# A change to a kernel

A Trainium2 kernel in raw Bass. Each change is traced through the code before it is run; then its result is given, and at the end why.

## The inputs

From the reference program:

~~~python
D_MODEL = 1024
BATCH = 1
SEQ = 128
DEPTH = 2
DEC_BATCH = 1
DEC_SEQ = 512
PAST_LEN = 128
GRID_W = 64
H_HGRN = 4
DK_HGRN = 64
DV_HGRN = 64
HGRN_CHUNK = 32
H_MLA = 8
Q_RANK = 384
KV_RANK = 256
D_NOPE = 64
D_ROPE = 32
D_V = 64
D_QK = D_NOPE + D_ROPE
ROPE_THETA = 10000.0
Q_BLOCK = 128
G_FNET = 4
C_FNET = 64
W_HGRN = H_HGRN * DV_HGRN
W_MLA = H_MLA * D_V
W_FNET = G_FNET * C_FNET
MIX_WIDTH = W_HGRN + W_MLA + W_FNET
IN_SIZES = (H_HGRN * DK_HGRN, H_HGRN * DK_HGRN, H_HGRN * DK_HGRN, W_HGRN, W_HGRN, Q_RANK, KV_RANK, D_ROPE, W_FNET)
IN_WIDTH = sum(IN_SIZES)
D_FF = 2816
N_MOD = 9
EPS = 1e-6
kernel_name = 'hybrid_hgrn2_mla_fnet_diffusion_step'
_drawn_inputs = setup_inputs
def setup_inputs(seed: int = 0) -> dict:
    key = jax.random.key(seed)
    ks = jax.random.split(key, 24)
    f32 = jnp.float32
    def nrm(k, shape, scale):
        return jax.random.normal(k, shape, f32) * scale
    def gain(k, shape):
        return 1.0 + 0.05 * jax.random.normal(k, shape, f32)
    return {
        'x_prompt': nrm(ks[0], (BATCH, SEQ, D_MODEL), 1.0),
        'x_sample': nrm(ks[1], (DEC_BATCH, DEC_SEQ, D_MODEL), 1.0),
        'cache_ckv': nrm(ks[2], (DEC_BATCH, DEPTH, PAST_LEN, KV_RANK), 1.0),
        'cache_krope': nrm(ks[3], (DEC_BATCH, DEPTH, PAST_LEN, D_ROPE), 1.0),
        'state_hgrn': nrm(ks[4], (DEC_BATCH, DEPTH, 2, H_HGRN, DK_HGRN, DV_HGRN), 0.5),
        'c': nrm(ks[5], (DEC_BATCH, D_MODEL), 1.0),
        'c_ctx': nrm(ks[6], (D_MODEL,), 1.0),
        'ada_w': nrm(ks[7], (DEPTH, D_MODEL, N_MOD * D_MODEL), 0.5 * D_MODEL ** -0.5),
        'ada_b': nrm(ks[8], (DEPTH, N_MOD * D_MODEL), 0.01),
        'norm_g': gain(ks[9], (DEPTH, 3, D_MODEL)),
        'ffn_w_gu': nrm(ks[10], (DEPTH, 2, D_MODEL, 2 * D_FF), D_MODEL ** -0.5),
        'ffn_w_down': nrm(ks[11], (DEPTH, 2, D_FF, D_MODEL), D_FF ** -0.5),
        'w_in': nrm(ks[12], (DEPTH, D_MODEL, IN_WIDTH), D_MODEL ** -0.5),
        'hgrn_lb': nrm(ks[13], (DEPTH, 2, H_HGRN * DK_HGRN), 0.5),
        'hgrn_norm_g': gain(ks[14], (DEPTH, DV_HGRN)),
        'mla_q_norm_g': gain(ks[15], (DEPTH, Q_RANK)),
        'mla_w_q_up': nrm(ks[16], (DEPTH, Q_RANK, H_MLA * D_QK), Q_RANK ** -0.5),
        'mla_kv_norm_g': gain(ks[17], (DEPTH, KV_RANK)),
        'mla_w_kv_up': nrm(ks[18], (DEPTH, KV_RANK, H_MLA * (D_NOPE + D_V)), KV_RANK ** -0.5),
        'mla_qk_norm_g': gain(ks[19], (DEPTH, 2, D_QK)),
        'mla_out_norm_g': gain(ks[20], (DEPTH, W_MLA)),
        'fnet_w': nrm(ks[21], (DEPTH, G_FNET, C_FNET, C_FNET), C_FNET ** -0.5),
        'fnet_norm_g': gain(ks[22], (DEPTH, W_FNET)),
        'w_out': nrm(ks[23], (DEPTH, MIX_WIDTH, D_MODEL), MIX_WIDTH ** -0.5),
    }
def setup_inputs(seed=0):
    import zlib
    import numpy as np
    out = dict(_drawn_inputs(seed))
    spreads = {}
    factors = {'cache_krope': 3.025,
     'state_hgrn': 8.0,
     'hgrn_norm_g': 8.0,
     'mla_q_norm_g': 8.0,
     'mla_qk_norm_g': 8.0,
     'mla_out_norm_g': 3.492,
     'fnet_norm_g': 5.395}
    for name, (base, spread) in spreads.items():
        noise = np.random.default_rng([zlib.crc32(name.encode()), seed]).standard_normal(out[name].shape)
        drawn = base * np.exp(spread * noise) if base else spread * noise
        out[name] = __import__('jax').numpy.asarray(drawn.astype(out[name].dtype))
    for name, factor in factors.items():
        out[name] = (out[name] * factor).astype(out[name].dtype)
    return out
~~~

## The kernel

This version passes the check below. Parts that the changes do not touch are left out, as marked.

~~~python
import numpy as np
import concourse.bass as bass
from concourse import mybir
from contextlib import ExitStack
P = 128
D_MODEL = 1024
KT = D_MODEL // P
LAT, CTX, PAST = 512, 128, 128
T = LAT + CTX
HT = T // 2
KEYS = T + PAST
HK = KEYS // 2
# ... lines 13 to 16 left out
N_MOD = 9
MT = N_MOD * KT
# ... lines 19 to 25 stand in the diff
             (1, 0): ((1, 4, (True, True)), (4, 5, (True, False)), (5, 6, (False, False))), (1, 1): ((0, 5, (False, False)),)}
ADA_COUNT = {(0, 0): -1, (0, 1): 7, (1, 0): 26, (1, 1): 0}
ADA_DOWN = 11
N_WIN = 9
N_QUP = 2
N_OUT = 4
H_MLA, D_NOPE, D_ROPE, D_V = 8, 64, 32, 64
D_QK = D_NOPE + D_ROPE
Q_RANK, KV_RANK = 384, 256
QT_, KVT = Q_RANK // P, KV_RANK // P
EPS = 1e-6
C = 64
NC_LAT, NC_CTX = LAT // C, CTX // C
NCH = NC_LAT + NC_CTX
NU = 2 * NCH
LEVELS = (1, 2, 4, 8, 16, 32)
N_FFN = sum(p + KT for p in FF_PARTS)
PER_LAYER = 2 * N_FFN + N_WIN + 1 + N_QUP + N_OUT
AT_FFN = (0, PER_LAYER - N_FFN)
AT_WIN = N_FFN
AT_OUT = AT_WIN + N_WIN + 1 + N_QUP
U_Q, U_F, U_V, U_GATE, U_CQ, U_CKV, U_KR, U_FN, N_U = 0, 2, 6, 8, 10, 13, 15, 16, 18
# ... lines 48 to 56 left out
    def __init__(self, sem, per, first=0):
        self.sem, self.per, self.first = sem, per, first
    def at(self, layer, k):
        return layer * self.per + (k + self.first)
def build(nc, xT, condT, cond_b, ada_p, ada_first, ada_second, ada_b, params, lb, gu_p, down_a, down_b, win_p, kv_p, q_p, out_p, fnet_w, ckvT, kropeT,
# ... lines 62 to 65 left out
    with ctx:
        def sem(name):
            return ctx.enter_context(nc.semaphore(name))
        def signal(name, per, first=0):
            return Signal(sem(name), per, first)
        def sb(name, shape, dt=fp32):
            return ctx.enter_context(nc.sbuf_tensor(name, shape, dt))
        X = sb("X", [P, KT, T])
        H_hi = sb("H_hi", [P, KT, T], fp32r)
        H_lo = sb("H_lo", [P, KT, T], fp32r)
        raw = [sb(f"raw{i}", [P, CHUNK]) for i in range(2)]
        W_hi = [sb(f"W_hi{i}", [P, CHUNK], fp32r) for i in range(2)]
        W_lo = [sb(f"W_lo{i}", [P, CHUNK], fp32r) for i in range(2)]
        ada_bt = sb("ada_bt", [P, 2 * (DEPTH * N_ADA + ADA_FIRST), 1])
        konst = sb("konst", [P, 5 * P])
        ones, pair_ones, ident = (konst[:, i * P:(i + 1) * P] for i in range(3))
# ... lines 82 to 85 left out
        gates = sb("gates", [P, 3, KT, 2])
        cond = sb("cond", [P, KT, 2])
        cond_f = sb("cond_f", [P, KT, 2])
# ... lines 89 to 97 left out
        ckvc = sb("ckvc", [P, KVT, PAST])
        krc = sb("krc", [P, PAST])
        fin_s = sb("fin_s", [P, 2, 2, C])
# ... lines 101 to 105 left out
        TB, KB = 4 * T, 4 * KEYS
        def at(name, offset, shape, dt=fp32):
            size = 4
            for n in shape[1:]:
                size *= n
            assert offset + size <= ROOM, (name, offset + size, ROOM)
            return nc.alloc_sbuf_tensor_at(name, shape, dt, offset=R0 + offset)
        first_raw = at("first_raw", 0, [P, PIECES_T + PIECES_V, D_MODEL])
# ... lines 114 to 123 left out
        U = at("U", 0, [P, N_U, T])
        E0 = N_U * TB
        dft_t = at("dft_t", E0, [P, 8 * LAT + 2 * P])
        Y = at("Y", E0 + 17408, [P, 5, 4 * P])
# ... lines 128 to 138 left out
        masks = at("masks", E0 + 12 * TB + 16 * NCH * C, [P, 7, C])
        rope_t = at("rope_t", E0 + 12 * TB + 16 * NCH * C + 28 * C, [P, 2 * LAT + P])
        cos, sin = rope_t[64:96, 0:LAT], rope_t[64:96, LAT:2 * LAT]
        turn = rope_t[0:D_QK, 2 * LAT:2 * LAT + P]
        Ktok = at("Ktok", U_F * TB, [P, 2 * NU, C])
# ... lines 144 to 160 stand in the diff
        qsq = at("qsq", E1, [D_QK, 2, T])
        qraw = at("qraw", E1 + 2 * TB, [D_QK, 2, T])
        qrs = at("qrs", E1 + 4 * TB, [D_QK, 1, T])
        E2 = 12 * KB + 8 * TB
# ... lines 165 to 167 left out
        osq = at("osq", 0, [P, 4, T])
        ors = at("ors", 4 * TB, [P, T])
        PS = ctx.enter_context(nc.psum_tensor("PS", [P, 8, 512], fp32))
        flat = PS[:, :, :].rearrange("p b n -> p (b n)")
        in_tiles = flat.rearrange("p (u c) -> p u c", c=P)
        landed = [signal(f"weights_landed{i}", 8 * PER_LAYER) for i in range(2)]
        hi_ready = signal("weights_hi_ready", PER_LAYER)
        split_ready = signal("weights_split", PER_LAYER)
        chunk_done = signal("chunk_multiplied", PER_LAYER, 2)
        emptied = signal("chunk_emptied", PER_LAYER, 2)
        const_landed = sem("const_landed")
        setup = signal("setup_step", 0)
        par_landed = signal("par_landed", 64)
        first_landed = [sem(f"first_ada_landed{i}") for i in range(PIECES_T + PIECES_V + 1)]
        first_sum = sem("first_ada_summed")
        cond_landed = signal("cond_landed", 16)
        cond_ready = signal("cond_silu", 1)
        tables_landed = signal("tables_landed", 32)
# ... lines 186 to 208 left out
        mixed = signal("mix_ready", KT)
        mix_hi = signal("mix_hi_ready", KT)
        mix_lo = signal("mix_lo_ready", KT)
# ... lines 212 to 225 left out
        hrs_ready = signal("hgrn_rsqrt", 1)
        csq_ready = signal("latent_squares", 1)
# ... lines 228 to 236 stand in the diff
            for what in ("proj", "copied", "squares", "sums", "rsqrt", "normed", "turned_mm", "turned"):
                heads[kind, what] = signal(f"{kind}_{what}", H_MLA)
        v_mm = signal("v_rows", 6)
        v_ready = signal("v_rows_copied", 6)
        UNITS = [(h, t) for h in range(H_MLA) for t in range(5)]
# ... lines 242 to 249 left out
        osq_ready = signal("mla_squares", 1)
        ostat_mm = signal("mla_sums", 1)
        ors_ready = signal("mla_rsqrt", 1)
# ... lines 253 to 256 left out
        def col(name, k=0):
            return par[:, PK[name][0] + k:PK[name][0] + k + 1]
        def halves(bank, n=HT, rows=slice(0, P)):
            return PS[rows, bank:bank + 2, 0:n]
        def two(ap, n=HT):
            return ap.rearrange("p (j n) -> p j n", n=n)
# ... lines 263 to 286 left out
        def _(sp):
# ... lines 288 to 297 stand in the diff
                sp.dma_start(raw[p][:, :], gu_p[p]).then_inc(landed[p].sem, 16)
            with sp.Fori(0, DEPTH) as l:
                def load_ffn(f, c):
                    for part, (size, down) in enumerate(zip(FF_PARTS, (down_a, down_b))):
# ... lines 302 to 332 left out
        def _(pool):
# ... lines 334 to 341 left out
            with pool.Fori(0, DEPTH) as l:
                for f in range(2):
# ... lines 344 to 349 left out
                    for part in range(2):
                        q0 = FF_PARTS[0] * part
                        for a, b, loads in ADA_LOADS[f, part]:
                            with pool.Fori(a, b) as i:
# ... lines 354 to 356 left out
                                    low(l, 2 * i + (f * FT + q0 + p), 2 * i + p, p)
# ... lines 358 to 363 stand in the diff
            def split_hi(l, c, p):
                act.wait_ge(landed[p].sem, landed[p].at(l, 8 * (c - p) + 16))
                act.wait_ge(chunk_done.sem, chunk_done.at(l, c - 1))
                act.activation(W_hi[p][:, :], raw[p][:, :], ACT.Copy).then_inc(hi_ready.sem, 1)
            def rsqrt(out, src, width):
                act.activation(out, src, ACT.Ln, bias=eps[0:out.shape[0], :], scale=1.0 / width)
                act.drain()
                return act.activation(out, out, ACT.Exp, scale=-0.5)
            def log_exp_tables():
                act.preload_act_table_set("natural_log_exp_and_others")
            act.sem_inc(f_lo.sem, 2)
            for dst, src in ((cond, condT), (lbt, lb), (konst, consts), (ada_bt, ada_b), (cond_bc, cond_b)):
                act.dma_start(dst[tuple(slice(None) for _ in dst.shape)], src).then_inc(const_landed, 16)
            act.dma_start(X[:, :, :], xT).then_inc(x_landed, 16)
            act.wait_ge(const_landed, 80)
            act.activation(cond_f[:, :, :], cond[:, :, :], ACT.Silu)
# ... lines 380 to 392 stand in the diff
                act.activation(sq2[:, p, :], X[:, bass.ds(k, 1), :].rearrange("p o t -> p (o t)"),
                               ACT.Square).then_inc(sq_ready.sem, 1)
            def norm(l, j):
                log_exp_tables()
                act.wait_ge(stat_mm.sem, stat_mm.at(l, j + 1))
                rsqrt(two(rsq[:, :]), halves(0), D_MODEL).then_inc(rs_ready.sem, 1)
# ... lines 399 to 428 left out
            with act.Fori(0, DEPTH) as l:
# ... lines 430 to 441 left out
                def empty_u(l, c, p, t):
                    act.wait_ge(chunk_done.sem, chunk_done.at(l, c + 1))
                    act.activation(U[:, bass.ds(t, 1), :].rearrange("p o (j n) -> p (o j) n", n=HT), halves(4 * p), ACT.Copy)
                    act.activation(U[:, bass.ds(t + 1, 1), :].rearrange("p o (j n) -> p (o j) n", n=HT), halves(4 * p + 2),
                                   ACT.Copy).then_inc(emptied.sem, 1)
# ... lines 447 to 453 left out
                for g in range(2):
                    act.wait_ge(spec_mm.sem, spec_mm.at(l, g + 1))
                    act.activation(spec[:, g, 0:LAT], PS[:, 5 + g, :], ACT.Copy)
                    act.activation(spec[:, g, LAT:T], PS[:, 7, g * P:(g + 1) * P], ACT.Copy).then_inc(spec_ready.sem, 1)
                for g in range(2):
# ... lines 459 to 464 stand in the diff
                to_hi(l, fmix, 6, 2)
                act.wait_ge(mix_lo.sem, mix_lo.at(l, 2))
                for t in (U_Q, U_GATE):
                    act.activation(U[:, t:t + 2, :], U[:, t:t + 2, :], ACT.Silu)
                act.activation(KP[:, :, :, :].rearrange("p d a t -> p (d a) t"), U[:, U_F:U_F + 4, :], ACT.Sigmoid, scale=-1.0)
                act.drain()
                act.activation(U[:, U_F:U_F + 4, :], U[:, U_F:U_F + 4, :], ACT.Sigmoid).then_inc(gates_ready.sem, 1)
# ... lines 472 to 477 stand in the diff
                act.wait_ge(kt_mm.sem, kt_mm.at(l, 1))
                act.activation(Ktok[:, :, :].rearrange("p u v -> p (u v)"), flat[:, 0:2 * NU * C],
# ... lines 480 to 502 stand in the diff
                        act.wait_ge(sg["copied"].sem, sg["copied"].at(l, h + 1))
                        act.activation(ksq[:, h % 2, :], kraw[:, h % 2, :], ACT.Square).then_inc(sg["squares"].sem, 1)
                    else:
                        act.wait_ge(sg["proj"].sem, sg["proj"].at(l, h + 1))
                        src = halves(2 * (h % 2), rows=slice(0, D_QK))
                        if h >= 2:
                            act.wait_ge(heads["q", "normed"].sem, heads["q", "normed"].at(l, h - 1))
                        act.activation(two(qraw[:, h % 2, :]), src, ACT.Copy).then_inc(sg["copied"].sem, 1)
                        act.activation(two(qsq[:, h % 2, :]), src, ACT.Square).then_inc(sg["squares"].sem, 1)
                def head_rsqrt(l, kind, h):
                    n = HK if kind == "k" else HT
                    out = krs[:, h % 2, :] if kind == "k" else qrs[:, 0, :]
                    act.wait_ge(heads[kind, "sums"].sem, heads[kind, "sums"].at(l, h + 1))
# ... lines 516 to 518 left out
                    rsqrt(two(out, n), halves(4, n, slice(0, D_QK)), D_QK).then_inc(heads[kind, "rsqrt"].sem, 1)
                for h in range(H_MLA + 1):
                    if h < H_MLA:
                        squares(l, "k", h)
# ... lines 523 to 528 stand in the diff
                        squares(l, "q", h)
                    if h >= 1:
                        head_rsqrt(l, "q", h - 1)
                    if h == 5:
                        split_hi(l, AT_OUT, 0)
# ... lines 534 to 541 left out
                def copy_pt(l, u):
# ... lines 543 to 546 left out
                    act.activation(probs_t[:, u % 2, 0:w], flat[:, 2048:2048 + w], ACT.Copy).then_inc(pt_ready.sem, 1)
# ... lines 548 to 550 left out
                    if u < len(UNITS):
                        exp(l, u)
# ... lines 553 to 559 stand in the diff
                        split_hi(l, 2 * i + (AT_OUT + p + 1), 1 - p)
                        for t in range(2):
                            square_x(l, 1, 2 * i + (AT_OUT + p + 1), 4 * i + (2 * p + t), t)
                norm(l, 2)
                act.wait_ge(cond_landed.sem, cond_landed.at(l, 16))
                act.activation(cond_bc[:, :, :], cond_bc[:, :, :], ACT.Silu).then_inc(cond_ready.sem, 1)
                ffn(l, 1, AT_FFN[1])
        @block.vector
        def _(dve):
            def split_lo(l, c, p):
                dve.wait_ge(hi_ready.sem, hi_ready.at(l, c + 1))
                dve.tensor_tensor(W_lo[p][:, :], raw[p][:, :], W_hi[p][:, :].bitcast(fp32),
                                  ALU.subtract).then_inc(split_ready.sem, 1)
            dve.sem_inc(chunk_done.sem, 2)
# ... lines 574 to 577 left out
            dve.drain()
            for i in range(2):
                done = dve.tensor_tensor(lbt[:, i, :], lbt[:, i, :], rest[:, 0, :], ALU.subtract)
            done.then_inc(setup.sem, 1)
            dve.wait_ge(setup.sem, 3)
            dve.tensor_tensor(lbt[:, 0, :], lbs[:, 0, :], lbs[:, 1, :], ALU.add)
            dve.drain()
            dve.reciprocal(lbt[:, 0, :], lbt[:, 0, :])
            dve.drain()
            dve.tensor_tensor(rest[:, 1, :], lbs[:, 0, :], lbt[:, 0, :], ALU.mult)
            dve.tensor_tensor(lbt[:, 1, :], lbs[:, 1, :], lbt[:, 0, :], ALU.mult)
            dve.memset(rest[:, 0, :], 1.0)
            dve.drain()
# ... lines 591 to 599 stand in the diff
            def chunk_sums():
                for t in range(2):
# ... lines 602 to 604 left out
            def add_bias(tile, count, src, bias_at):
                dve.tensor_tensor(mod[:, bass.ds(tile, count), :], src,
                                  ada_bt[:, bass.ds(bias_at, count), :].to_broadcast([P, count, 2]), ALU.add)
            for n in range(PIECES_V):
# ... lines 609 to 615 stand in the diff
            dve.memset(sum_x, 0.0)
            dve.drain()
            for k in range(KT):
                dve.wait_ge(sq_ready.sem, k + 1)
# ... lines 620 to 625 stand in the diff
            def add_squares(l, j, k, p):
                dve.wait_ge(sq_ready.sem, sq_ready.at(l, k + (j * KT + 1)))
                dve.tensor_tensor(sum_x, sum_x, sq2[:, p, :], ALU.add).then_inc(sq_used.sem, 1)
                dve.drain()
# ... lines 630 to 713 left out
            with dve.Fori(0, DEPTH) as l:
# ... lines 715 to 786 left out
                for r in range(NC_LAT - 1):
                    for a in range(2):
# ... lines 789 to 793 left out
                        if r == 1:
                            carry(0, a, last_c, fin_s[:, 0, a, :])
# ... lines 796 to 801 stand in the diff
                dve.drain()
# ... lines 803 to 825 stand in the diff
                    dve.wait_ge(heads["k", "proj"].sem, heads["k", "proj"].at(l, h + 1))
                    dve.tensor_copy(two(kraw[0:D_NOPE, h % 2, :], HK), halves(2 * (h % 2), HK, slice(0, D_NOPE)))\
                       .then_inc(heads["k", "copied"].sem, 1)
                def norm_head(l, kind, h):
                    dve.wait_ge(heads[kind, "rsqrt"].sem, heads[kind, "rsqrt"].at(l, h + 1))
# ... lines 831 to 912 left out
        def _(pe):
            def mm(out, lhs, rhs, start, stop):
                return nc.tensor.matmul(out, lhs, rhs, start=start, stop=stop)
# ... lines 916 to 929 left out
            def begin(l, c):
                pe.wait_ge(split_ready.sem, split_ready.at(l, c + 1))
                pe.wait_ge(emptied.sem, emptied.at(l, c - 1))
            def weights(p, off, step=0):
                return lambda k: (W_hi[p][:, off + k * step:off + k * step + P], W_lo[p][:, off + k * step:off + k * step + P])
            def h_tile(k, j):
                return H_hi[:, k, j * HT:(j + 1) * HT], H_lo[:, k, j * HT:(j + 1) * HT]
# ... lines 937 to 940 left out
            def two_tiles(p):
                split_product(outs(4 * p), weights(p, 0, 2 * P), h_tile, KT)
                return split_product(outs(4 * p + 2), weights(p, P, 2 * P), h_tile, KT)
            def sums(bank, stat, src, n=HT):
                for j in range(2):
                    for k, s in enumerate(src):
                        last = mm(PS[0:stat.shape[1], bank + j, 0:n], stat, s[:, j * n:(j + 1) * n], k == 0, k == len(src) - 1)
                return last
# ... lines 949 to 964 stand in the diff
                first_chunk(l, 2 * f, c)
                begin(l, c + 1)
                two_tiles(1).then_inc(chunk_done.sem, 1)
                for n, part in enumerate(FF_PARTS):
                    with pe.Fori(1 - n, part // 2) as i:
                        for p in range(2):
                            begin(l, 2 * i + (c + p))
                            two_tiles(p).then_inc(chunk_done.sem, 1)
                    done += part
                    c += part
                    with pe.Fori(0, KT // 2) as i:
                        for p in range(2):
                            begin(l, 2 * i + (c + p))
                            pe.wait_ge(f_lo.sem, f_lo.at(l, f * FT + done - 2))
                            split_product(outs(4 * p), weights(p, 0, P), f_tile, part,
                                          before=(part - 2, f_lo.sem, f_lo.at(l, f * FT + done)))\
# ... lines 981 to 987 stand in the diff
                    last = mm(PS[:, 7, 2 * n:2 * n + 2], first_raw[:, n, k * P:(k + 1) * P], cond_f[:, k, :],
                              k == 0, k == KT - 1)
            last.then_inc(first_sum, 1)
            with pe.Fori(0, DEPTH) as l:
# ... lines 992 to 996 left out
                two_tiles(1).then_inc(chunk_done.sem, 1)
                with pe.Fori(1, 4) as i:
                    for p in range(2):
                        begin(l, 2 * i + (AT_WIN + p))
                        two_tiles(p).then_inc(chunk_done.sem, 1)
                begin(l, AT_WIN + 8)
                two_tiles(0).then_inc(chunk_done.sem, 1)
# ... lines 1004 to 1011 left out
                for g in range(2):
# ... lines 1013 to 1017 left out
                    for s in range(2):
                        o = 8 * LAT + s * P
                        last = mm(PS[:, 7, g * P:(g + 1) * P], Y[:, 4, 2 * P * g + P * s:2 * P * g + P * (s + 1)],
# ... lines 1021 to 1024 left out
                for g in range(2):
                    pe.wait_ge(spec_ready.sem, spec_ready.at(l, g + 1))
                    for j in range(2):
                        last = mm(PS[:, 2 * g + j, 0:HT], fw_t[:, g, :], spec[:, g, j * HT:(j + 1) * HT], True, True)
                    last.then_inc(fn_mm.sem, 1)
                pe.wait_ge(fsq_ready.sem, fsq_ready.at(l, 1))
                sums(4, ones, [fsq[:, g, :] for g in range(2)]).then_inc(fstat_mm.sem, 1)
                def turn_units(src, n):
                    hold()
                    for r, units in alternate(n):
                        rows = slice(C * r, C * r + C)
                        for u in units:
                            last = mm(flat[rows, u * C:(u + 1) * C], src[rows, u * C:(u + 1) * C], ident[rows, rows],
                                      True, True)
# ... lines 1039 to 1048 stand in the diff
                    for r, units in alternate(NU):
                        rows = slice(C * r, C * r + C)
                        for u in units:
                            if li == 0:
# ... lines 1053 to 1057 left out
                            last = mm(flat[rows, o:o + C], keys, queries, True, True)
                    last.then_inc(lev_mm.sem, 1)
# ... lines 1060 to 1064 left out
                for r, units in alternate(2 * NU):
                    rows = slice(C * r, C * r + C)
                    for u in units:
                        last = mm(flat[rows, u * C:(u + 1) * C], Ktok[rows, u, :], Vtok[rows, u % NU, :], True, True)
# ... lines 1069 to 1071 left out
                for r, units in alternate(NU):
                    rows = slice(C * r, C * r + C)
                    for u in units:
# ... lines 1075 to 1081 left out
                        for n, (w, x) in enumerate(parts):
                            last = mm(out, w, x, n == 0, n == len(parts) - 1)
                last.then_inc(o_mm.sem, 1)
                pe.wait_ge(hsq_ready.sem, hsq_ready.at(l, 1))
                for b in range(0, 2 * T, 512):
# ... lines 1087 to 1096 stand in the diff
                        pe.wait_ge(heads[kind, what].sem, heads[kind, what].at(l, h - 1))
                    if kind == "k":
                        last = split_product(outs(2 * (h % 2), HK), weights(1, P * h, H_MLA * P),
                                             lambda k, j: (ck_hi[:, k, j * HK:(j + 1) * HK], ck_lo[:, k, j * HK:(j + 1) * HK]),
                                             KVT)
                    else:
                        last = split_product(outs(2 * (h % 2)), weights(h // 4, P * (h % 4), 4 * P),
                                             lambda k, j: (cq_hi[:, k, j * HT:(j + 1) * HT], cq_lo[:, k, j * HT:(j + 1) * HT]),
                                             QT_)
                    last.then_inc(heads[kind, "proj"].sem, 1)
                def head_sums(l, kind, h):
                    pe.wait_ge(heads[kind, "squares"].sem, heads[kind, "squares"].at(l, h + 1))
                    if h >= 1:
                        pe.wait_ge(heads[kind, "rsqrt"].sem, heads[kind, "rsqrt"].at(l, h))
                    src, n = (ksq, HK) if kind == "k" else (qsq, HT)
                    sums(4, ones[0:D_QK, 0:D_QK], [src[:, h % 2, :]], n).then_inc(heads[kind, "sums"].sem, 1)
                def exchange(l, kind, h):
                    pe.wait_ge(heads[kind, "normed"].sem, heads[kind, "normed"].at(l, h + 1))
                    if h >= 1:
# ... lines 1116 to 1126 stand in the diff
                        exchange(l, "k", h - 3)
                pe.wait_ge(heads["k", "copied"].sem, heads["k", "copied"].at(l, H_MLA))
                v_w = [w[1][:, :].rearrange("p (k h x) -> p k h x", k=KVT, h=H_MLA)[:, :, :, D_NOPE:] for w in (W_hi, W_lo)]
                for t in range(6):
                    if t >= 4:
                        pe.wait_ge(v_ready.sem, v_ready.at(l, t - 3))
                    split_product([PS[:, t % 4, :]], lambda k: (ck_hi[:, k, t * P:(t + 1) * P], ck_lo[:, k, t * P:(t + 1) * P]),
                                  lambda k, j: (v_w[0][:, k], v_w[1][:, k]), KVT).then_inc(v_mm.sem, 1)
# ... lines 1135 to 1140 stand in the diff
                    if h < H_MLA:
                        project(l, "q", h)
                    if 1 <= h <= H_MLA:
# ... lines 1144 to 1146 left out
                    if h in (3, 7):
                        pe.drain().then_inc(chunk_done.sem, 1)
                pe.wait_ge(q_ready.sem, q_ready.at(l, 1))
                def scores(l, u):
# ... lines 1151 to 1154 left out
                    if t < 4:
                        mm(PS[:, b, :], q, K_t[:, h, 0:LAT], True, True)
                        last = mm(PS[:, b + 1, 0:PAST], q, K_t[:, h, T:KEYS], True, True)
                    else:
                        last = mm(PS[:, b, 0:CTX], q, K_t[:, h, LAT:T], True, True)
                    last.then_inc(sc_mm.sem, 1)
                def turn_probs(l, u):
# ... lines 1162 to 1164 left out
                    for k in range(5 if UNITS[u][1] < 4 else 1):
                        last = nc.tensor.transpose(in_tiles[:, 16 + k, :], probs[:, u % 2, k * P:(k + 1) * P], ident)
                    last.then_inc(pt_mm.sem, 1)
                def attend(l, u):
# ... lines 1169 to 1173 left out
                    for k, vt in enumerate(tiles):
                        last = mm(PS[C * (h % 2):C * (h % 2) + C, 6 + u % 2, 0:P], V[:, vt, h * D_V:(h + 1) * D_V],
                                  probs_t[:, u % 2, k * P:(k + 1) * P], k == 0, k == len(tiles) - 1)
                    last.then_inc(pv_mm.sem, 1)
                n = len(UNITS)
                for u in range(n + 2):
                    if u < n:
                        scores(l, u)
                    if 1 <= u <= n:
# ... lines 1183 to 1193 stand in the diff
                norm(l, 2)
# ... lines 1195 to 1299 left out
~~~

## The check

Each version is built for the chip and then run in the instruction-level simulator with its race detector on. The run must end, and the outputs must be finite and agree with the reference within bounds. A version can fail by a data race, a semaphore race, a deadlock, NaN or inf, wrong values, a read of memory that it has not written, or a refusal by the build. The simulator fills memory that was never written with NaN and refuses most reads of bytes that still belong to an earlier tile.

## Change 1, to the kernel above

~~~diff
--- before.py
+++ after.py
@@ -19,7 +19,7 @@
 CHUNK = 2048
 N_ADA = MT // 2
 ADA_FIRST = 8
-PIECES_T, PIECES_V = 6, 8
+PIECES_T, PIECES_V = 8, 6
 ADA_LOOPS = {(0, 0): ((1, 6, 7),), (0, 1): ((0, 4, 27), (4, 5, None)),
              (1, 0): ((1, 5, -2), (5, 6, None)), (1, 1): ((0, 5, None),)}
 ADA_LOADS = {(0, 0): ((1, 6, (True, True)),), (0, 1): ((0, 3, (True, True)), (3, 4, (True, False)), (4, 5, (False, False))),
@@ -144,17 +144,17 @@
         Kc = [at(f"Kc{i}", t * TB, [P, 2 * T]) for i, t in enumerate((U_V, U_FN))]
         hsq = at("hsq", E0, [P, 2 * T])
         hrs = at("hrs", E0 + 2 * TB, [P, 2 * T])
-        hmix = at("hmix", E0 + 8 * TB, [P, 2, T])
-        csq = at("csq", 0, [P, 5, T])
-        crs = at("crs", 5 * TB, [P, 2, T])
-        ck_hi = at("ck_hi", E0, [P, KVT, KEYS], fp32r)
-        ck_lo = at("ck_lo", E0 + 2 * KB, [P, KVT, KEYS], fp32r)
-        cq_hi = at("cq_hi", E0 + 4 * KB, [P, QT_, T], fp32r)
-        cq_lo = at("cq_lo", E0 + 4 * KB + 3 * TB, [P, QT_, T], fp32r)
+        hmix = at("hmix", E0 + 4 * TB + 4 * KEYS * 4, [P, 2, T])
+        csq_q = at("csq_q", E0 + 12 * TB, [P, QT_, T])
+        csq_kv = at("csq_kv", E0 + 8 * TB, [P, KVT, T])
+        crs = at("crs", E0 + 14 * TB, [P, 2, T])
+        cq_hi, cq_lo = H_hi[:, 2:2 + QT_, :], H_lo[:, 2:2 + QT_, :]
+        ck_hi = at("ck_hi", E0 + 4 * TB, [P, KVT, KEYS], fp32r)
+        ck_lo = at("ck_lo", E0 + 4 * TB + 2 * KB, [P, KVT, KEYS], fp32r)
         K_t = at("K_t", 0, [D_QK, H_MLA, KEYS])
         V = at("V", 8 * KB, [P, 6, H_MLA * D_V])
         ksq = at("ksq", 12 * KB, [D_QK, 2, KEYS])
-        E1 = E0 + 4 * KB + 6 * TB
+        E1 = E0 + 6 * TB + 4 * KB
         kraw = at("kraw", E1, [D_QK, 2, KEYS])
         krs = at("krs", E1 + 2 * KB, [D_QK, 2, KEYS])
         Q_t = at("Q_t", 12 * KB, [D_QK, H_MLA, T])
@@ -228,9 +228,12 @@
         cstat_mm = signal("latent_sums", 1)
         crs_ready = signal("latent_rsqrt", 1)
         c_normed = signal("latent_normed", 1)
-        c_hi = signal("latent_hi", 1)
-        c_lo = signal("latent_lo", 1)
-        stored = signal("cache_stored", 48)
+        cq_hi_ready = signal("query_latent_hi", 1)
+        cq_lo_ready = signal("query_latent_lo", 1)
+        ck_hi_ready = signal("key_latent_hi", 1)
+        ck_lo_ready = signal("key_latent_lo", 1)
+        stored = signal("cache_stored", 32)
+        state_stored = signal("state_stored", 16)
         q_ready = signal("queries_ready", 1)
         heads = {}
         for kind in "kq":
@@ -288,10 +291,10 @@
             def load(l, c, p, src, size):
                 sp.wait_ge(split_ready.sem, split_ready.at(l, c - 1))
                 sp.dma_start(raw[p][:, 0:size], src).then_inc(landed[p].sem, 16)
-            for n in range(PIECES_V):
-                sp.dma_start(first_raw[:, PIECES_T + n, :], ada_second[n]).then_inc(first_landed[PIECES_T + n], 16)
-                if n < PIECES_T:
-                    sp.dma_start(first_raw[:, n, :], ada_first[n]).then_inc(first_landed[n], 16)
+            for n in range(PIECES_T):
+                sp.dma_start(first_raw[:, n, :], ada_first[n]).then_inc(first_landed[n], 16)
+                if n < PIECES_V:
+                    sp.dma_start(first_raw[:, PIECES_T + n, :], ada_second[n]).then_inc(first_landed[PIECES_T + n], 16)
             sp.dma_start(ada_raw[:, :, :].rearrange("p k c -> p (k c)"), ada_p[0])\
               .then_inc(first_landed[-1], 16)
             for p in range(2):
@@ -358,6 +361,18 @@
                         if (f, part) == (0, 0):
                             with pool.Fori(0, KT) as i:
                                 load_ada(l, f, i + (ADA_DOWN + 1))
+                    if f == 0:
+                        pool.wait_ge(crs_ready.sem, crs_ready.at(l, 1))
+                        for k in range(QT_ + KVT):
+                            pool.tensor_tensor(U[:, U_CQ + k, :], U[:, U_CQ + k, :], crs[:, k // QT_, :], ALU.mult)
+                        pool.drain()
+                        for k in range(QT_ + KVT):
+                            gain = col("q_g", k) if k < QT_ else col("kv_g", k - QT_)
+                            pool.tensor_scalar(U[:, U_CQ + k, :], U[:, U_CQ + k, :], gain, None, ALU.mult)
+                        pool.drain().then_inc(c_normed.sem, 1)
+                        pool.wait_ge(cq_hi_ready.sem, cq_hi_ready.at(l, 1))
+                        pool.tensor_tensor(cq_lo, U[:, U_CQ:U_CQ + QT_, :], cq_hi.bitcast(fp32),
+                                           ALU.subtract).then_inc(cq_lo_ready.sem, 1)
             pool.wait_ge(f_lo.sem, f_lo.at(DEPTH, 0))
         @block.scalar
         def _(act):
@@ -380,13 +395,13 @@
             act.activation(cond_bc[:, :, :], cond_bc[:, :, :], ACT.Silu).then_inc(setup.sem, 1)
             act.wait_ge(setup.sem, 2)
             act.activation(lbs[:, :, :], lbt[:, :, :], ACT.Exp).then_inc(setup.sem, 1)
-            act.wait_ge(landed[0].sem, 16)
-            act.activation(W_hi[0][:, :], raw[0][:, :], ACT.Copy).then_inc(hi_ready.sem, 1)
             act.wait_ge(x_landed, 16)
             for k in range(KT):
                 if k >= 2:
                     act.wait_ge(sq_used.sem, k - 1)
                 act.activation(sq2[:, k % 2, :], X[:, k, :], ACT.Square).then_inc(sq_ready.sem, 1)
+            act.wait_ge(landed[0].sem, 16)
+            act.activation(W_hi[0][:, :], raw[0][:, :], ACT.Copy).then_inc(hi_ready.sem, 1)
             def square_x(l, j, c, k, p):
                 act.wait_ge(emptied.sem, emptied.at(l, c))
                 act.wait_ge(sq_used.sem, sq_used.at(l, k + (j * KT - 1)))
@@ -459,6 +474,8 @@
                     act.wait_ge(fn_mm.sem, fn_mm.at(l, g + 1))
                     sq = act.activation(two(fsq[:, g, :]), halves(2 * g), ACT.Square)
                 sq.then_inc(fsq_ready.sem, 1)
+                act.activation(csq_q[:, :, :], U[:, U_CQ:U_CQ + QT_, :], ACT.Square)
+                act.activation(csq_kv[:, :, :], U[:, U_CKV:U_CKV + KVT, :], ACT.Square).then_inc(csq_ready.sem, 1)
                 log_exp_tables()
                 act.wait_ge(fstat_mm.sem, fstat_mm.at(l, 1))
                 rsqrt(two(frs[:, :]), halves(4), 2 * P).then_inc(frs_ready.sem, 1)
@@ -472,6 +489,14 @@
                 act.wait_ge(vt_mm.sem, vt_mm.at(l, 1))
                 act.activation(Vtok[:, :, :].rearrange("p u v -> p (u v)"), flat[:, 0:NU * C],
                                ACT.Copy).then_inc(v_tok.sem, 1)
+                log_exp_tables()
+                act.wait_ge(cstat_mm.sem, cstat_mm.at(l, 1))
+                rsqrt(two(crs[:, 0, :]), halves(6), Q_RANK)
+                rsqrt(two(crs[:, 1, :]), halves(4), KV_RANK).then_inc(crs_ready.sem, 1)
+                act.wait_ge(c_normed.sem, c_normed.at(l, 1))
+                act.activation(cq_hi, U[:, U_CQ:U_CQ + QT_, :], ACT.Copy).then_inc(cq_hi_ready.sem, 1)
+                act.dma_start(ckv_out[l], U[:, U_CKV:U_CKV + KVT, LAT:T]).then_inc(stored.sem, 16)
+                act.dma_start(kr_out[l], U[64:96, U_KR, LAT:T]).then_inc(stored.sem, 16)
                 act.wait_ge(lev_ready.sem, lev_ready.at(l, 2 + len(LEVELS)))
                 act.dma_start(S[:, 0, :, 0, :], state[l, :, 0]).then_inc(s0_landed.sem, 16)
                 act.dma_start(S[:, 1, :, NC_LAT - 1, :], state[l, :, 1]).then_inc(s0_landed.sem, 16)
@@ -480,23 +505,14 @@
                                ACT.Copy).then_inc(k_tok.sem, 1)
                 act.wait_ge(o_mm.sem, o_mm.at(l, 1))
                 act.activation(hsq[:, :], flat[:, 5 * 512:5 * 512 + 2 * T], ACT.Square).then_inc(hsq_ready.sem, 1)
-                log_exp_tables()
+                act.activation(ck_hi[:, :, 0:T], U[:, U_CKV:U_CKV + KVT, :], ACT.Copy)
+                act.activation(ck_hi[:, :, T:KEYS], ckvc[:, :, :], ACT.Copy).then_inc(ck_hi_ready.sem, 1)
                 act.wait_ge(hstat_mm.sem, hstat_mm.at(l, 1))
                 rsqrt(hrs[:, :], flat[:, 0:2 * T], C).then_inc(hrs_ready.sem, 1)
                 to_hi(l, hmix, 0, 2)
-                act.wait_ge(mix_lo.sem, mix_lo.at(l, 4))
-                act.activation(csq[:, :, :], U[:, U_CQ:U_CQ + 5, :], ACT.Square).then_inc(csq_ready.sem, 1)
-                act.wait_ge(cstat_mm.sem, cstat_mm.at(l, 1))
-                rsqrt(two(crs[:, 0, :]), halves(0), Q_RANK)
-                rsqrt(two(crs[:, 1, :]), halves(2), KV_RANK).then_inc(crs_ready.sem, 1)
-                act.wait_ge(c_normed.sem, c_normed.at(l, 1))
-                act.activation(cq_hi[:, :, :], U[:, U_CQ:U_CQ + QT_, :], ACT.Copy)
-                act.activation(ck_hi[:, :, 0:T], U[:, U_CKV:U_CKV + KVT, :], ACT.Copy)
-                act.activation(ck_hi[:, :, T:KEYS], ckvc[:, :, :], ACT.Copy).then_inc(c_hi.sem, 1)
-                act.dma_start(ckv_out[l], U[:, U_CKV:U_CKV + KVT, LAT:T]).then_inc(stored.sem, 16)
-                act.dma_start(kr_out[l], U[64:96, U_KR, LAT:T]).then_inc(stored.sem, 16)
-                act.dma_start(state_out[l], fin_s[:, :, :, :]).then_inc(stored.sem, 16)
-                act.wait_ge(stored.sem, stored.at(l, 48))
+                act.dma_start(state_out[l], fin_s[:, :, :, :]).then_inc(state_stored.sem, 16)
+                act.wait_ge(stored.sem, stored.at(l, 32))
+                act.wait_ge(ck_lo_ready.sem, ck_lo_ready.at(l, 1))
                 def squares(l, kind, h):
                     sg = {what: heads[kind, what] for what in ("copied", "squares", "proj")}
                     if kind == "k":
@@ -523,6 +539,7 @@
                     if h >= 1:
                         head_rsqrt(l, "k", h - 1)
                 split_hi(l, AT_WIN + 11, 1)
+                act.wait_ge(state_stored.sem, state_stored.at(l, 16))
                 act.wait_ge(emptied.sem, emptied.at(l, AT_WIN + 10))
                 for h in range(H_MLA + 1):
                     if h < H_MLA:
@@ -553,7 +570,7 @@
                 act.wait_ge(om_ready.sem, om_ready.at(l, len(UNITS)))
                 act.activation(osq[:, :, :], O_m[:, :, :], ACT.Square).then_inc(osq_ready.sem, 1)
                 act.wait_ge(ostat_mm.sem, ostat_mm.at(l, 1))
-                rsqrt(two(ors[:, :]), halves(0), H_MLA * D_V).then_inc(ors_ready.sem, 1)
+                rsqrt(two(ors[:, :]), halves(4), H_MLA * D_V).then_inc(ors_ready.sem, 1)
                 to_hi(l, O_m, 2, 4)
                 with act.Fori(0, N_OUT // 2) as i:
                     for p in range(2):
@@ -591,9 +608,6 @@
             dve.tensor_copy(lbs[:, 1, :], lbt[:, 1, :])
             dve.memset(lbs[:, 0, :], 0.0)
             dve.drain().then_inc(setup.sem, 2)
-            dve.wait_ge(hi_ready.sem, 1)
-            dve.tensor_tensor(W_lo[0][:, :], raw[0][:, :], W_hi[0][:, :].bitcast(fp32),
-                              ALU.subtract).then_inc(split_ready.sem, 1)
             def tile_sum(w, g, to):
                 dve.scalar_tensor_tensor(unused[:, :], w, 1.0, cond_bc[:, g, :], ALU.mult, ALU.mult, accum_out=to)
                 dve.drain()
@@ -609,7 +623,7 @@
                 dve.wait_ge(first_landed[PIECES_T + n], 16)
                 for g in range(2):
                     tile_sum(first_raw[:, PIECES_T + n, :], g, gates[:, 0, n, g:g + 1])
-            add_bias(PIECES_T, PIECES_V, gates[:, 0, :, :], PIECES_T)
+            add_bias(PIECES_T, PIECES_V, gates[:, 0, 0:PIECES_V, :], PIECES_T)
             dve.wait_ge(first_landed[-1], 16)
             chunk_sums()
             add_bias(PIECES_T + PIECES_V, 2, ada_sum[:, :, :], PIECES_T + PIECES_V)
@@ -620,6 +634,9 @@
                 dve.tensor_tensor(sum_x, sum_x, sq2[:, k % 2, :], ALU.add).then_inc(sq_used.sem, 1)
                 dve.drain()
             dve.drain().then_inc(sum_ready.sem, 1)
+            dve.wait_ge(hi_ready.sem, 1)
+            dve.tensor_tensor(W_lo[0][:, :], raw[0][:, :], W_hi[0][:, :].bitcast(fp32),
+                              ALU.subtract).then_inc(split_ready.sem, 1)
             dve.wait_ge(first_sum, 1)
             add_bias(0, PIECES_T, PS[:, 7, 0:2 * PIECES_T].rearrange("p (t g) -> p t g", g=2), 0)
             dve.drain()
@@ -796,6 +813,13 @@
                             carry(1, a, NC_LAT, fin_s[:, 1, a, :])
                     dve.drain()
                 dve.drain().then_inc(s_ready.sem, 1)
+                dve.wait_ge(ck_hi_ready.sem, ck_hi_ready.at(l, 1))
+                dve.tensor_tensor(ck_lo[:, :, 0:T], U[:, U_CKV:U_CKV + KVT, :], ck_hi[:, :, 0:T].bitcast(fp32), ALU.subtract)
+                dve.tensor_tensor(ck_lo[:, :, T:KEYS], ckvc[:, :, :], ck_hi[:, :, T:KEYS].bitcast(fp32), ALU.subtract)
+                for b in range(2):
+                    dve.tensor_copy(kraw[64:96, b, 0:T], U[64:96, U_KR, :])
+                    dve.tensor_copy(kraw[64:96, b, T:KEYS], krc[64:96, :])
+                dve.drain().then_inc(ck_lo_ready.sem, 1)
                 dve.wait_ge(hrs_ready.sem, hrs_ready.at(l, 1))
                 dve.scalar_tensor_tensor(hmix[:, :, :].rearrange("p a t -> p (a t)"), flat[:, 5 * 512:5 * 512 + 2 * T],
                                          col("hgrn_g"), hrs[:, :], ALU.mult, ALU.mult)
@@ -803,23 +827,7 @@
                 for a in range(2):
                     dve.tensor_tensor(hmix[:, a, :], hmix[:, a, :], U[:, U_GATE + a, :], ALU.mult).then_inc(mixed.sem, 1)
                 to_lo(l, hmix, 0, 2)
-                dve.wait_ge(crs_ready.sem, crs_ready.at(l, 1))
-                for k in range(QT_):
-                    dve.scalar_tensor_tensor(U[:, U_CQ + k, :], U[:, U_CQ + k, :], col("q_g", k), crs[:, 0, :],
-                                             ALU.mult, ALU.mult)
-                for k in range(KVT):
-                    dve.scalar_tensor_tensor(U[:, U_CKV + k, :], U[:, U_CKV + k, :], col("kv_g", k), crs[:, 1, :],
-                                             ALU.mult, ALU.mult)
-                for b in range(2):
-                    dve.tensor_copy(kraw[64:96, b, 0:T], U[64:96, U_KR, :])
-                    dve.tensor_copy(kraw[64:96, b, T:KEYS], krc[64:96, :])
-                dve.drain().then_inc(c_normed.sem, 1)
-                dve.wait_ge(c_hi.sem, c_hi.at(l, 1))
-                dve.tensor_tensor(cq_lo[:, :, :], U[:, U_CQ:U_CQ + QT_, :], cq_hi[:, :, :].bitcast(fp32), ALU.subtract)
-                dve.tensor_tensor(ck_lo[:, :, 0:T], U[:, U_CKV:U_CKV + KVT, :], ck_hi[:, :, 0:T].bitcast(fp32), ALU.subtract)
-                dve.tensor_tensor(ck_lo[:, :, T:KEYS], ckvc[:, :, :], ck_hi[:, :, T:KEYS].bitcast(fp32),
-                                  ALU.subtract).then_inc(c_lo.sem, 1)
-                dve.wait_ge(stored.sem, stored.at(l, 48))
+                dve.wait_ge(stored.sem, stored.at(l, 32))
                 def copy_k(l, h):
                     if h:
                         dve.drain()
@@ -949,16 +957,19 @@
             def norm(l, j):
                 pe.wait_ge(sum_ready.sem, sum_ready.at(l, j + 1))
                 sums(0, ones, [sum_x]).then_inc(stat_mm.sem, 1)
+            def abreast(k, start, stop):
+                for n in range(4):
+                    off = 2 * P * k + P * (n // 2)
+                    w = W_hi[0][:, off:off + P], W_lo[0][:, off:off + P]
+                    h = h_tile(k, n % 2)
+                    for i, (x, y) in enumerate(((w[0], h[0]), (w[1], h[0]), (w[0], h[1]))):
+                        last = mm(PS[:, n, 0:HT], x, y, start and i == 0, stop and i == 2)
+                return last
             def first_chunk(l, j, c):
                 begin(l, c)
                 for k in range(KT):
                     pe.wait_ge(h_lo.sem, h_lo.at(l, j * KT + k + 1))
-                    for n in range(4):
-                        off = 2 * P * k + P * (n // 2)
-                        w = W_hi[0][:, off:off + P], W_lo[0][:, off:off + P]
-                        h = h_tile(k, n % 2)
-                        for i, (x, y) in enumerate(((w[0], h[0]), (w[1], h[0]), (w[0], h[1]))):
-                            last = mm(PS[:, n, 0:HT], x, y, k == 0 and i == 0, k == KT - 1 and i == 2)
+                    last = abreast(k, k == 0, k == KT - 1)
                 last.then_inc(chunk_done.sem, 1)
             def ffn(l, f, c):
                 done = 0
@@ -981,7 +992,7 @@
                                 .then_inc(chunk_done.sem, 1)
                     c += KT
             pe.wait_ge(const_landed, 80)
-            pe.wait_ge(setup.sem, 5)
+            pe.wait_ge(setup.sem, 1)
             for n in range(PIECES_T):
                 pe.wait_ge(first_landed[n], 16)
                 for k in range(KT):
@@ -1039,10 +1050,15 @@
                     return last
                 pe.wait_ge(mix_lo.sem, mix_lo.at(l, 2))
                 turn_units(U[:, U_V:U_V + 2, :].rearrange("p a t -> p (a t)"), NU).then_inc(vt_mm.sem, 1)
+                pe.wait_ge(csq_ready.sem, csq_ready.at(l, 1))
+                sums(6, ones, [csq_q[:, k, :] for k in range(QT_)])
+                sums(4, ones, [csq_kv[:, k, :] for k in range(KVT)]).then_inc(cstat_mm.sem, 1)
                 pe.wait_ge(v_tok.sem, v_tok.at(l, 1))
                 q_raw = U[:, U_Q:U_Q + 2, :].rearrange("p a t -> p (a t)")
                 for li in range(1 + len(LEVELS)):
                     pe.wait_ge(lev_ready.sem, lev_ready.at(l, li + 1 if li else 2))
+                    if li == 1:
+                        pe.wait_ge(crs_ready.sem, crs_ready.at(l, 1))
                     if li >= 2:
                         pe.wait_ge(merged.sem, merged.at(l, li - 1))
                     hold()
@@ -1087,10 +1103,6 @@
                     n = min(512, 2 * T - b)
                     last = mm(flat[:, b:b + n], pair_ones, hsq[:, b:b + n], True, True)
                 last.then_inc(hstat_mm.sem, 1)
-                pe.wait_ge(csq_ready.sem, csq_ready.at(l, 1))
-                sums(0, ones, [csq[:, k, :] for k in range(QT_)])
-                sums(2, ones, [csq[:, QT_ + k, :] for k in range(KVT)]).then_inc(cstat_mm.sem, 1)
-                pe.wait_ge(c_lo.sem, c_lo.at(l, 1))
                 def project(l, kind, h):
                     if h >= 2:
                         what = "copied" if kind == "k" else "squares"
@@ -1116,11 +1128,15 @@
                         pe.wait_ge(heads[kind, "turned"].sem, heads[kind, "turned"].at(l, h))
                     src = K_t if kind == "k" else Q_t
                     mm(PS[:, 6, :], turn, src[:, h, 0:LAT], True, True).then_inc(heads[kind, "turned_mm"].sem, 1)
+                pe.wait_ge(hrs_ready.sem, hrs_ready.at(l, 1))
+                pe.wait_ge(ck_lo_ready.sem, ck_lo_ready.at(l, 1))
                 pe.wait_ge(tables_landed.sem, tables_landed.at(l, 32))
                 pe.wait_ge(split_ready.sem, split_ready.at(l, AT_WIN + 10))
                 for h in range(H_MLA + 3):
                     if h < H_MLA:
                         project(l, "k", h)
+                    if h == 1:
+                        pe.wait_ge(mixed.sem, mixed.at(l, 4))
                     if 1 <= h <= H_MLA:
                         head_sums(l, "k", h - 1)
                     if h >= 3:
@@ -1135,6 +1151,7 @@
                 pe.drain().then_inc(chunk_done.sem, 1)
                 pe.wait_ge(emptied.sem, emptied.at(l, AT_WIN + 10))
                 pe.wait_ge(split_ready.sem, split_ready.at(l, AT_WIN + 11))
+                pe.wait_ge(cq_lo_ready.sem, cq_lo_ready.at(l, 1))
                 for h in range(H_MLA + 3):
                     if h == 4:
                         pe.wait_ge(split_ready.sem, split_ready.at(l, AT_WIN + 12))
@@ -1183,11 +1200,19 @@
                         turn_probs(l, u - 1)
                     if u >= 2:
                         attend(l, u - 2)
-                pe.wait_ge(osq_ready.sem, osq_ready.at(l, 1))
-                sums(0, ones, [osq[:, k, :] for k in range(4)]).then_inc(ostat_mm.sem, 1)
-                pe.wait_ge(mix_lo.sem, mix_lo.at(l, KT))
+                begin(l, AT_OUT)
+                for n, k in enumerate((6, 7, 0, 1, 2, 3, 4, 5)):
+                    if n == 2:
+                        pe.wait_ge(osq_ready.sem, osq_ready.at(l, 1))
+                        sums(4, ones, [osq[:, t, :] for t in range(4)]).then_inc(ostat_mm.sem, 1)
+                    if n >= 4:
+                        pe.wait_ge(mix_lo.sem, mix_lo.at(l, n + 1))
+                    last = abreast(k, n == 0, n == KT - 1)
+                last.then_inc(chunk_done.sem, 1)
+                begin(l, AT_OUT + 1)
+                two_tiles(1).then_inc(chunk_done.sem, 1)
                 hold()
-                with pe.Fori(0, N_OUT // 2) as i:
+                with pe.Fori(1, N_OUT // 2) as i:
                     for p in range(2):
                         begin(l, 2 * i + (AT_OUT + p))
                         two_tiles(p).then_inc(chunk_done.sem, 1)
~~~

### Trace

1. Hunks in order.
- `PIECES_T, PIECES_V = 8, 6`: sizes `first_raw`, the `first_landed` list and PSUM bank 7 columns.
- Layout: `hmix`, `csq_q`, `csq_kv`, `crs`, `ck_hi`, `ck_lo` move; `cq_hi`/`cq_lo` become views of `H_hi`/`H_lo` tiles 2 to 4.
- Signals: `c_hi`/`c_lo` become four; `stored` drops to 32 per layer; `state_stored` is 16.
- SP load order follows the new piece counts.
- Pool, after f == 0: scales `U` tiles 10 to 14, increments `c_normed`, forms `cq_lo`.
- Act start: X squares precede the first weight split.
- Act: latent squares early, `crs` after `v_tok`, stores early, `ck_hi` after `o_mm`, `state_stored` wait, `ors` from banks 4 and 5.
- DVE: first `W_lo` later, `gates` slice 0:6, `ck_lo` and `kraw` fills moved, old latent block removed.
- PE: `abreast` factored out, `setup` wait 5 becomes 1, latent sums in banks 6,7 and 4,5, a `crs_ready` wait at `li == 1`, new waits around the heads, output chunk 0 split around `ostat`.

2. Pieces: 8 + 6 + 2 = 16 = 2 * `ADA_FIRST`. The SP loop n = 0..7 loads second pieces at n = 0..5, indices 8..13, and `first_landed[14]` is the ada piece. PE writes bank 7 columns 0:16, and `add_bias` reads `2 * PIECES_T` = 16. `gates[:, 0, 0:6, :]` gives six biases. Counts agree; the host packing is left out.

3. Bytes: TB = 2560, KB = 3072, E0 = 18 TB = 46080. `csq_q` is E0 + 12..15 TB, `crs` E0 + 14..16 TB, and `masks` begin at E0 + 16 TB. `crs[0]` shares bytes with the third `csq_q` tile, but Act writes `crs` only after `cstat_mm`, when PE has read all of `csq_q`. `csq_kv` at E0 + 8..10 TB lies inside `Y` (E0 + 17408..27648). `Y` was read before `spec_mm`, and `fn_mm` precedes the squares. Where `S`, `KP`, `Vtok`, `spec` and `fsq` lie is left out. E1 = E0 + 6 TB + 4 KB is unchanged in value. `ck` ends at E0 + 4 TB + 4 KB, where `hmix` begins, and `hmix` ends at E1. No overlap there.

4. Pool operands: `tensor_tensor` and `tensor_scalar` on SBUF only, with a [P, 1] gain; the Trainium skill bars Pool from PSUM. Multiply, drain, multiply stay on each core's own partitions. `crs_ready` orders Pool after Act's squares and PE's sums. Act waits `c_normed` before `cq_hi` and before the DMA of the CKV tiles. Those are closed.

5. Startup: `pe.wait_ge(setup.sem, 1)`. Is `cond_f` ready then? Increments seen: Act's `cond_bc` Silu, which follows the `cond_f` Silu, gives +1; DVE's `done.then_inc(setup.sem, 1)` gives +1; Act's Exp gives +1; DVE's drain gives +2; total 5. The old wait for 5 needed all of them. A wait for 1 can be met by DVE's subtraction alone, unless the left-out four lines ahead of it wait for Act. `first_landed[n]` orders DMA data, not Act's write. If no such wait exists, PE's `cond_f[:, k, :]` read is unordered with the Silu, and the wait has two possible increments. This stays open on unseen lines.

6. PSUM for the latents. `vt_mm` fills banks 0 to 2; the sums use banks 6,7 and 4,5. PE passed `mix_lo` 2, so `frs` has left banks 4,5. Act reads `crs` inputs after `cstat_mm`; PE's level 0 may run beside it, and `li == 1` waits `crs_ready`. The offset of `o` is left out. Act's chain `cstat_mm`, `crs_ready`, `c_normed` needs only PE and Pool, neither of which needs Act past `v_tok` except for `crs_ready`, which Act raises before it waits for `c_normed`, so no cycle is seen.

7. H views: the window matmuls have finished with `H_hi` by then. `fmix` uses tiles 6,7, `hmix` 0,1, and `O_m` 2..5 after the query projections. `cq` in 2..4 is clear of those.

8. `U_CQ` lifetime. Pool reads it last:
`pool.tensor_tensor(cq_lo, U[:, U_CQ:U_CQ + QT_, :], cq_hi.bitcast(fp32), ...)`, bytes 10 TB..13 TB = 25600..33280. What reuses them? `V = at("V", 8 * KB, [P, 6, H_MLA * D_V])` is 24576..36864, covering all three tiles. `K_t` ends at 24576 and does not touch them.
Who waits for that read? `cq_lo_ready` has one waiter, `pe.wait_ge(cq_lo_ready.sem, cq_lo_ready.at(l, 1))`, and it stands after the six V row products and after the `emptied` wait for AT_WIN + 10. The `cq_lo_ready` signal is new, so unchanged left-out lines cannot wait on it.

9. Follow layer 0. Act copies `cq_hi`, increments `cq_hi_ready`, and does not wait for Pool again before the V write. Pool starts the subtraction. Act goes on to `o_mm`, `ck_hi_ready`, `hrs`, `stored` 32 and `ck_lo_ready`; DVE forms `ck_lo` itself. PE waits `hrs_ready`, `ck_lo_ready`, tables and split, projects keys, then does `v_mm`. The copier out of PSUM is Act or DVE, since the Trainium skill says GpSimd cannot touch PSUM and DMA cannot either. That copier writes V after `v_mm`. None of these printed links passes through Pool's subtraction: the last Pool event any of them knows is `c_normed`, which precedes it. Formerly `cq_lo` was DVE's work and `c_lo` was waited by PE before any key projection. That order is gone. The Trainium skill treats engines as independent unless a semaphore orders them, so Pool's read of `U_CQ` and the V write are unordered, however long the usual gap.

10. Heads. `hstat` occupies banks 0 to 2, and `hrs_ready` precedes `project` at h = 0. DVE reads `o` from banks 5 to 7, and `mixed` 4 precedes `head_sums` in banks 4,5. `ck_lo_ready` covers `ck_hi`, `ck_lo` and the `kraw` key rows. `Q_t` reaches E0 + 4.4 TB, over `ck_hi`, but only after the PE drain following V. `stored` 32 covers the CKV and KR stores before DVE's head writes; `state_stored` guards `fin_s`.

11. Output. k runs 6,7,0,1, then 2..5 with `mix_lo` 5..8. `osq_ready` carries DVE's earlier `hmix` low writes. The sums take banks 4,5 while `abreast` keeps banks 0..3; Act has finished those probability copies by then. The loop now starts at 1, with chunk 1 issued by hand. Counts hold.

12. Weighing: step 9 is an unordered pair on every schedule as far as printed lines show. Step 5 is a second likely one, met earlier, and would show as an unordered `cond_f` read or as an ambiguous wait. Arithmetic and deadlock checks closed. The forecast is a data race, with the semaphore reading of step 5 as the alternative.

Verdict before the run: it fails with a data race (chance of passing: 14 in 100).

### Result

The version failed with a semaphore race.

~~~text
SemaphoreRace: PE (I-4823) waits for semaphore $107 setup_step >= 1, which can be met by Activation (I-1025) (incremented it to 1) and also by DVE (I-2475) (incremented it to 2): on hardware the wait may pass after either.
~~~

## Trying a fix

Step 5 found it: `setup_step` reaches 1 by Activation's I-1025 or 2 by DVE's I-2475 in the message's order, and PE's I-4823 waits for 1. A wait for 2 counts both. The late `cq_lo_ready` wait of steps 8 and 9 is the same kind of slip and moves before the key products.

~~~diff
--- before.py
+++ after.py
@@ -993,5 +993,5 @@
                     c += KT
             pe.wait_ge(const_landed, 80)
-            pe.wait_ge(setup.sem, 1)
+            pe.wait_ge(setup.sem, 2)
             for n in range(PIECES_T):
                 pe.wait_ge(first_landed[n], 16)
@@ -1131,4 +1131,5 @@
                 pe.wait_ge(hrs_ready.sem, hrs_ready.at(l, 1))
                 pe.wait_ge(ck_lo_ready.sem, ck_lo_ready.at(l, 1))
+                pe.wait_ge(cq_lo_ready.sem, cq_lo_ready.at(l, 1))
                 pe.wait_ge(tables_landed.sem, tables_landed.at(l, 32))
                 pe.wait_ge(split_ready.sem, split_ready.at(l, AT_WIN + 10))
@@ -1152,5 +1153,4 @@
                 pe.wait_ge(emptied.sem, emptied.at(l, AT_WIN + 10))
                 pe.wait_ge(split_ready.sem, split_ready.at(l, AT_WIN + 11))
-                pe.wait_ge(cq_lo_ready.sem, cq_lo_ready.at(l, 1))
                 for h in range(H_MLA + 3):
                     if h == 4:
~~~

The Exp increment follows Act's own wait for 2 and DVE's last one follows its wait for 3, so both come after the two counted. `cond_f` precedes the counted Silu. The moved wait puts Pool's subtraction before `v_mm`, and Pool needs only `cq_hi_ready`, so no cycle appears. The main risk is another fault in left-out placements or PSUM offsets. Chance of passing: 77 in 100.

The patched version passed the check.

The run, not made on a chip, confirms that a wait for 2 cures the ambiguity. That wait also holds PE for DVE's subtraction, which its products do not read; a count on the `cond_f` Silu alone would do. "The same kind of slip" is false: `cq_lo_ready` has one producer and was awaited too late. "Pool needs only" omits Pool's earlier wait for `crs_ready`, which adds no cycle on the printed lines. The moved wait, not tested alone, also holds the key products, which do not read `cq_lo`.

## Why change 1 failed

A wait is safe only if every increment beyond its count that could help meet it in place of one that it counts is ordered after the wait, or after the increments that it counts; with a count of 1, neither holds for the two first ones. The old count of 5 needed all of 1, 1, 1 and 2. A chip could be harmed: if DVE counts first, PE may read `cond_f[:, k, :]` before the Silu writes it, and `first_landed[n]` orders only the DMA. No chip run shows this.

The trace in hindsight. Step 5 counted right and named both producers, then closed with "This stays open on unseen lines." The printed code leaned the other way: the subtraction touches `lbt` and `rest`, not `cond`, and the printed `dve.wait_ge(setup.sem, 3)` comes after it. A threshold falling from 5 to 1 with two first increments was enough to forecast a semaphore race.

Step 12 ranked the data race of step 9 first, although the `setup` wait is met during startup, before any layer.

No run shows step 9's fault: the first stopped earlier, and the patched version already carried the moved wait. On the printed lines the overlap is real, `U_CQ` at 25600..33280 inside V's 24576..36864. The patched version orders that pair, since PE now waits for `cq_lo_ready` before `v_mm`.

To carry over. When a change lowers the threshold of a wait on a semaphore that several engines increment, list every increment that could reach the new value, and require that the wait cannot pass without the one from the producer of the data, and that each increment it does not count, if it could help meet the wait in place of one it counts, is ordered after the wait or after the increments it counts.
